# A change to a kernel

A Trainium2 kernel in Tile for eight cores. Each change is traced through the code before it is run; then its result is given, and at the end why.

## The inputs

From the reference program:

~~~python
D_MODEL = 1024
BATCH = 1
SEQ = 2048
DEPTH = 1
N_MIXERS = 4
EXPAND = 2
EXP_WIDTH = EXPAND * D_MODEL
CHUNK = 128
GM_HEADS = 8
GM_HEAD_DIM = EXP_WIDTH // GM_HEADS
CONV_WIDTH = 31
SHORT_CONV_WIDTH = 3
POOL_WINDOWS = (2, 4, 8, 16)
POOL_GROUP = EXP_WIDTH // len(POOL_WINDOWS)
EPS = 1e-6
N_GM = (DEPTH + 3) // N_MIXERS
N_CV = (DEPTH + 2) // N_MIXERS
N_SC = (DEPTH + 1) // N_MIXERS
N_PL = DEPTH // N_MIXERS
kernel_name = "hybrid_interleaved_conv_pool_gmlp_encoder"
_first_inputs = setup_float32
_narrow_inputs = setup_float32
~~~

The reference program's inputs, by name, type and shape, before any split over the cores:

~~~text
x: bfloat16 [1, 2048, 1024]
c: bfloat16 [1, 1024]
norm_g: bfloat16 [1, 1024]
ada_w: bfloat16 [1, 1024, 3072]
ada_b: bfloat16 [1, 3072]
gm_w_in: bfloat16 [1, 1024, 6144]
gm_ln_g: bfloat16 [1, 2048]
gm_ln_b: bfloat16 [1, 2048]
gm_sp_w: bfloat16 [1, 8, 128, 128]
gm_sp_b: bfloat16 [1, 8, 128]
gm_w_out: bfloat16 [1, 2048, 1024]
cv_w_in: bfloat16 [0, 1024, 6144]
cv_dw_w: bfloat16 [0, 31, 2048]
cv_dw_b: bfloat16 [0, 2048]
cv_ln_g: bfloat16 [0, 2048]
cv_ln_b: bfloat16 [0, 2048]
cv_w_out: bfloat16 [0, 2048, 1024]
sc_w_in: bfloat16 [0, 1024, 8192]
sc_conv_w: bfloat16 [0, 3, 2048]
sc_w_out: bfloat16 [0, 2048, 1024]
pl_w_in: bfloat16 [0, 1024, 4096]
pl_w: bfloat16 [0, 4, 512, 512]
pl_b: bfloat16 [0, 4, 512]
pl_scale: bfloat16 [0, 2048]
pl_w_out: bfloat16 [0, 2048, 1024]
final_g: bfloat16 [1024]
~~~

## The kernel

This version passes the check below.

~~~python
import concourse.bass as bass
from concourse import mybir
from concourse.libnrt import PhysicalAddress
from concourse.masks import make_identity
from concourse.replica_groups import get_dma_mask_from_physical, logical_to_physical_core_id
BF = mybir.dt.bfloat16
F32 = mybir.dt.float32
ACT = mybir.ActivationFunctionType
ALU = mybir.AluOpType
ENG = mybir.EngineType
ALL8 = ("core_a", "core_b", "hbm")
EPS = 1e-6
R = 32
G = 128 // R
N = 1024 // G
NP = 256 // R
def input_shard_spec():
    return {"x": (None, ALL8, None)}
def kernel(tc, ins, outs):
    nc = tc.nc
    out = outs[0]
    out2 = out[0] if len(out.shape) == 3 else out
    x = ins["x"][0]
    w_in = ins["gm_w_in"][0]
    w_out = ins["gm_w_out"][0]
    sp_w = ins["gm_sp_w"][0]
    ada_w = ins["ada_w"][0].rearrange("(k p) n -> p k n", p=128)
    ada_b = ins["ada_b"].rearrange("o (k p) -> (o k) p", p=128)
    def rows128(name):
        return ins[name].rearrange("o (k p) -> (o k) p", p=128)
    with (
        tc.sbuf_pool(name="cst", bufs=1) as cst,
        tc.sbuf_pool(name="wts", bufs=1) as wts,
        tc.sbuf_pool(name="act", bufs=1) as act,
        tc.sbuf_pool(name="tmp", bufs=3) as tmp,
        tc.psum_pool(name="ps", bufs=1) as ps,
        tc.manual_schedule(engines={ENG.PE, ENG.DVE, ENG.Activation, ENG.Pool, ENG.SP}),
    ):
        nc.scalar.preload_act_table(ACT.Silu)
        x_sb = [cst.tile([128, 1024], BF, name=f"x{t}", tag=f"x{t}") for t in range(2)]
        nc.sync.dma_start(out=x_sb[0][:], in_=x[0:128, :])
        nc.sync.dma_start(out=x_sb[1][:, 0:512], in_=x[128:256, 0:512])
        crow = cst.tile([8, 128], BF, name="crow")
        nc.sync.dma_start(out=crow[:], in_=rows128("c"))
        vec = cst.tile([42, 128], BF, name="vec")
        nc.sync.dma_start(out=vec[0:8, :], in_=rows128("norm_g"))
        nc.gpsimd.dma_start(out=vec[10:26, :], in_=rows128("gm_ln_g"))
        nc.gpsimd.dma_start(out=vec[26:42, :], in_=rows128("gm_ln_b"))
        pid_sp = nc.sync.partition_id()
        pid = nc.scalar.partition_id()
        ada_sb = [cst.tile([128, 4, 256], BF, name=f"ada{i}") for i in range(2)]
        for i in range(2):
            nc.scalar.dma_start(
                out=ada_sb[i][:], in_=ada_w[:, i * 4:(i + 1) * 4, bass.ds(pid * 256, 256)]
            )
        nc.scalar.dma_start(out=vec[8:10, :], in_=ada_b[bass.ds(pid * 2, 2), :])
        nc.scalar.dma_start(out=x_sb[1][:, 512:1024], in_=x[128:256, 512:1024])
        warm = cst.tile([128, 512], BF, name="warm")
        nc.vector.memset(warm[:], 0.0)
        mhalf = cst.tile([128, 2], F32, name="mhalf")
        nc.vector.memset(mhalf[:], -0.5)
        ones = cst.tile([128, 128], BF, name="ones")
        nc.vector.memset(ones[:], 1.0)
        epst = cst.tile([128, 1], F32, name="epst")
        nc.vector.memset(epst[:], EPS)
        ident = cst.tile([128, 128], BF, name="ident")
        make_identity(nc, ident[:])
        w4 = [wts.tile([128, 2, 512], BF, name=f"w4_{i}") for i in range(4)]
        w_sb = [
            None if j == 4 else wts.tile([128, 8, 512], BF, name=f"w{j}", tag=f"w{j}")
            for j in range(12)
        ]
        def w_src(j):
            return w_in[:, j * 512:(j + 1) * 512].rearrange("(k p) n -> p k n", p=128)
        spw_sb = cst.tile([64, 8, 256], BF, name="spw_sb", tag="spw")
        nc.sync.dma_start(
            out=spw_sb[:], in_=sp_w.rearrange("h (a two) q -> a h (two q)", two=2)
        )
        for i in range(1):
            nc.sync.dma_start(out=w4[i][:], in_=w_src(4)[:, 2 * i:2 * i + 2, :])
        mine = cst.tile([128, 2], F32, name="mine")
        every = cst.tile([128, 8, 2], F32, name="every")
        gmine = cst.tile([128, 1], F32, name="gmine")
        gevery = cst.tile([128, 8, 1], F32, name="gevery")
        rec = [cst.tile([128, 8, N], BF, name=f"rec{q}") for q in range(NP)]
        gv = [act.tile([128, 2048], BF, name=f"gv{t}") for t in range(2)]
        def warmup(n):
            for _ in range(n):
                d_ps = ps.tile([128, 512], F32, name="d_ps", tag="mm", bufs=4)
                nc.tensor.matmul(d_ps[:], lhsT=warm[:, 0:128], rhs=warm[:], start=True, stop=True)
        with tc.collective(
            replica_groups=[list(range(8))], shared_outs=[every[:], gevery[:]], sems=2,
        ) as cc:
            ss = cst.tile([128, 6], F32, name="ss")
            def square_act(t, lo, hi, col):
                nc.scalar.activation(
                    out=gv[0][:, t * 1024 + lo:t * 1024 + hi], in_=x_sb[t][:, lo:hi],
                    func=ACT.Square, scale=1.0 / 32, accum_out=ss[:, col:col + 1],
                )
            def square_dve(t, lo, hi, col):
                nc.vector.scalar_tensor_tensor(
                    gv[1][:, t * 1024 + lo:t * 1024 + hi], x_sb[t][:, lo:hi], 1.0 / 1024,
                    x_sb[t][:, lo:hi], op0=ALU.mult, op1=ALU.mult, accum_out=ss[:, col:col + 1],
                )
            rs = cst.tile([128, 2], F32, name="rs")
            dg = [cst.tile([128, 128], BF, name=f"dg{t}") for t in range(2)]
            square_act(0, 512, 1024, 0)
            square_dve(0, 0, 512, 1)
            square_dve(1, 0, 512, 2)
            nc.vector.scalar_tensor_tensor(
                rs[:, 0:1], ss[:, 0:1], EPS, ss[:, 1:2], op0=ALU.add, op1=ALU.add
            )
            nc.vector.tensor_scalar(ss[:, 5:6], ss[:, 2:3], EPS, None, op0=ALU.add)
            nc.gpsimd.tensor_tensor(rs[:, 0:1], rs[:, 0:1], mhalf[:, 0:1], op=ALU.pow)
            warmup(7)
            ct_ps = ps.tile([128, 8], BF, name="ct_ps", tag="mm", bufs=4)
            nc.tensor.transpose(ct_ps[:], crow[:], ident[0:8, 0:8])
            cact = cst.tile([128, 8], BF, name="cact")
            nc.scalar.activation(out=cact[:], in_=ct_ps[:], func=ACT.Silu)
            nc.scalar.preload_act_table(ACT.Gelu_apprx_tanh)
            warmup(3)
            vt_ps = ps.tile([128, 10], BF, name="vt_ps", tag="mm", bufs=4)
            nc.tensor.transpose(vt_ps[:], vec[0:10, :], ident[0:10, 0:10])
            cols = cst.tile([128, 10], F32, name="cols")
            nc.vector.tensor_copy(out=cols[:], in_=vt_ps[:])
            mod_ps = ps.tile([128, 2], F32, name="mod_ps", tag="mm", bufs=4)
            for k in range(8):
                for j in range(2):
                    go = nc.tensor.matmul(
                        mod_ps[:, j:j + 1],
                        lhsT=ada_sb[k // 4][:, k % 4, j * 128:(j + 1) * 128],
                        rhs=cact[:, k:k + 1], start=(k == 0 and j == 0), stop=(k == 7),
                        skip_group_check=True,
                    )
            nc.vector.tensor_scalar(dg[0][:], ident[:], rs[:, 0:1], None, op0=ALU.mult)
            nc.vector.tensor_tensor(mine[:], mod_ps[:], cols[:, 8:10], op=ALU.add)
            inc = cc.remote_dma_broadcast_einops(
                every[:], mine[:], remote_sem=cc.sems[0], repeat="R p f -> S p R f"
            )
            cc.wait_inc(cc.sems[0], inc, acquire=[every[:]])
            mod = every[:].rearrange("p r f -> p (r f)")
            square_act(1, 768, 1024, 3)
            square_dve(1, 512, 768, 4)
            nc.vector.scalar_tensor_tensor(
                rs[:, 1:2], ss[:, 4:5], ss[:, 5:6], ss[:, 3:4], op0=ALU.add, op1=ALU.add
            )
            nc.gpsimd.tensor_tensor(rs[:, 1:2], rs[:, 1:2], mhalf[:, 1:2], op=ALU.pow)
            nc.vector.tensor_scalar(dg[1][:], ident[:], rs[:, 1:2], None, op0=ALU.mult)
            xt = []
            for k2 in range(4):
                xt.append(ps.tile([128, 2, 256], F32, name="xt", tag=("sp", "acc")[k2 // 2], bufs=2))
            def normalise(t):
                for k in range(8):
                    nc.tensor.matmul(
                        xt[k % 2 + k // 4 * 2][:, k // 2 % 2, t * 128:(t + 1) * 128],
                        lhsT=x_sb[t][:, k * 128:(k + 1) * 128], rhs=dg[t][:], start=True, stop=True,
                    )
            normalise(0)
            spT = cst.tile([128, 8, 128], BF, name="spT")
            lcols = cst.tile([128, 42], F32, name="lcols")
            st_ps = ps.tile([128, 8, 128], BF, name="st_ps", tag="mm", bufs=4)
            for h in range(8):
                for b in range(2):
                    nc.tensor.transpose(
                        st_ps[:, h, b * 64:(b + 1) * 64],
                        spw_sb[:, h, b * 128:(b + 1) * 128], ident[0:64, 0:64],
                    )
            lt_ps = ps.tile([128, 42], BF, name="lt_ps", tag="mm", bufs=4)
            nc.tensor.transpose(lt_ps[:], vec[:], ident[0:42, 0:42])
            normalise(1)
            def gated(inst, after=None):
                tc.add_manual_dep(
                    inst.ins, (after or go).ins.name,
                    mybir.DependencyInfo(mybir.DependencyClass.Sync, mybir.DependencyReason.DATA),
                    reason="short messages go ahead of the bulk loads",
                )
            def load_w(j, half):
                ks = slice(half * 4, half * 4 + 4)
                gated(nc.sync.dma_start(out=w_sb[j][:, ks, :], in_=w_src(j)[:, ks, :]))
            for i in range(1, 4):
                gated(nc.sync.dma_start(out=w4[i][:], in_=w_src(4)[:, 2 * i:2 * i + 2, :]))
            load_w(5, 0)
            load_w(5, 1)
            load_w(6, 0)
            spb = cst.tile([128, 1024], BF, name="spb")
            gated(nc.sync.dma_start(
                out=spb[:], in_=ins["gm_sp_b"].rearrange("o h p -> (o h p)").partition_broadcast(128)))
            adag = cst.tile([128, 8, 128], BF, name="adag")
            gated(nc.sync.dma_start(out=adag[:], in_=ada_w[:, :, bass.ds(pid_sp * 128 + 2048, 128)]))
            grow = cst.tile([1, 128], BF, name="grow")
            gated(nc.sync.dma_start(out=grow[:], in_=ada_b[bass.ds(pid_sp + 16, 1), :]))
            load_w(6, 1)
            load_w(7, 0)
            load_w(7, 1)
            scl = cst.tile([128, 8], F32, name="scl")
            nc.vector.scalar_tensor_tensor(
                scl[:], mod[:, 8:16], 1.0, cols[:, 0:8], op0=ALU.add, op1=ALU.mult
            )
            hT = []
            for k in range(8):
                h = cst.tile([128, 256], BF, name=f"h{k}")
                src = xt[k % 2 + k // 4 * 2][:, k // 2 % 2, :]
                if k == 0:
                    for t in range(2):
                        sl = slice(t * 128, (t + 1) * 128)
                        nc.vector.tensor_scalar(
                            h[:, sl], src[:, sl], scl[:, k:k + 1], mod[:, k:k + 1],
                            op0=ALU.mult, op1=ALU.add,
                        )
                elif k % 2 == 0:
                    nc.vector.tensor_scalar(
                        h[:], src, scl[:, k:k + 1], mod[:, k:k + 1], op0=ALU.mult, op1=ALU.add
                    )
                else:
                    nc.scalar.activation(
                        out=h[:], in_=src, func=ACT.Identity, scale=scl[:, k:k + 1], bias=mod[:, k:k + 1]
                    )
                hT.append(h)
            nc.vector.tensor_copy(out=lcols[:], in_=lt_ps[:])
            nc.vector.tensor_copy(
                out=spT[:].rearrange("q h (a two) -> q h two a", two=2),
                in_=st_ps[:].rearrange("q h (two a) -> q h two a", two=2),
            )
            A = cst.tile([128, 16, 128], BF, name="A")
            def affine2():
                for b in range(2):
                    r_ps = ps.tile([128, 4, 128], F32, name="r_ps", tag="sp", bufs=2)
                    nc.tensor.matmul(
                        r_ps[:].rearrange("p h q -> p (h q)"), lhsT=ones[:],
                        rhs=spT[:, b * 4:(b + 1) * 4, :].rearrange("p h q -> p (h q)"),
                        start=True, stop=True,
                    )
                    for i in range(b * 8, b * 8 + 8):
                        nc.vector.scalar_tensor_tensor(
                            A[:, i, :], r_ps[:, i // 2 - b * 4, :], lcols[:, 26 + i:27 + i],
                            spb[:, (i // 2) * 128:(i // 2 + 1) * 128], op0=ALU.mult, op1=ALU.add,
                        )
            gm_done = []
            def gate_exchange():
                gm_ps = ps.tile([128, 1], F32, name="gm_ps", tag="acc", bufs=2)
                for k in range(8):
                    nc.tensor.matmul(
                        gm_ps[:], lhsT=adag[:, k, :], rhs=cact[:, k:k + 1],
                        start=(k == 0), stop=False,
                    )
                gm_done.append(nc.tensor.matmul(
                    gm_ps[:], lhsT=grow[:], rhs=ones[0:1, 0:1], start=False, stop=True
                ))
                nc.scalar.copy(out=gmine[:], in_=gm_ps[:])
                inc = cc.remote_dma_broadcast_einops(
                    gevery[:], gmine[:], remote_sem=cc.sems[1], repeat="R p f -> S p R f"
                )
                cc.wait_inc(cc.sems[1], inc, acquire=[gevery[:]])
            pm = cst.tile([128, 128], F32, name="pm")
            pmv = pm[:].rearrange("p (g r) -> p g r", r=R)
            idv = ident[:].rearrange("p (g r) -> p g r", r=R)
            psel = cst.tile([128, R], F32, name="psel")
            nc.gpsimd.tensor_copy(out=psel[:], in_=idv[:, 0, :])
            for g in range(1, G):
                nc.gpsimd.tensor_tensor(psel[:], psel[:], idv[:, g, :], op=ALU.add)
            for g in range(G):
                nc.gpsimd.tensor_copy(out=pmv[:, g, :], in_=psel[:])
            st = [act.tile([128, 4, 6], F32, name=f"st{t}") for t in range(2)]
            vhat = [act.tile([128, 2048], BF, name=f"vh{t}") for t in range(2)]
            rv = act.tile([128, 2], F32, name="rv")
            mv = [act.tile([128, 2], F32, name=f"mv{t}") for t in range(2)]
            for j in range(4):
                v_ps = [ps.tile([128, 512], F32, name="v_ps", tag="mm", bufs=4) for t in range(2)]
                for k in range(8):
                    for t in range(2):
                        nc.tensor.matmul(
                            v_ps[t][:], lhsT=hT[k][:, t * 128:(t + 1) * 128],
                            rhs=w4[k // 2][:, k % 2, :] if j == 0 else w_sb[4 + j][:, k, :],
                            start=(k == 0), stop=(k == 7),
                        )
                    if j == 2 and k == 1:
                        gate_exchange()
                        for jj in (0, 1, 2, 3, 8, 9, 10, 11):
                            gated(nc.sync.dma_start(out=w_sb[jj][:], in_=w_src(jj)), gm_done[0])
                for t in range(2):
                    sl = slice(j * 512, (j + 1) * 512)
                    nc.scalar.activation(out=gv[t][:, sl], in_=v_ps[t][:], func=ACT.Gelu_apprx_tanh)
                    nc.vector.bn_stats(out=st[t][:, j, :], in_=gv[t][:, sl])
                if j == 1:
                    affine2()
            for t in range(2):
                nc.vector.bn_aggr(out=mv[t][:], in_=st[t][:].rearrange("p a b -> p (a b)"))
                nc.vector.tensor_scalar(rv[:, t:t + 1], mv[t][:, 1:2], EPS, None, op0=ALU.add)
            nc.gpsimd.tensor_tensor(rv[:], rv[:], mhalf[:], op=ALU.pow)
            for t in range(2):
                nc.vector.tensor_scalar(
                    vhat[t][:], gv[t][:], mv[t][:, 0:1], rv[:, t:t + 1],
                    op0=ALU.subtract, op1=ALU.mult,
                )
        wo_sb = []
        for j in range(4):
            w = wts.tile([128, 4, 1024], BF, name=f"wo{j}", tag=f"w{4 + j}")
            gated(nc.sync.dma_start(
                out=w[:], in_=w_out[j * 512:(j + 1) * 512, :].rearrange("(k p) n -> p k n", p=128)
            ))
            wo_sb.append(w)
        fgq = cst.tile([128, N], BF, name="fgq")
        xqh = [
            cst.tile([128, NP // 2, N], BF, name="xq0", tag="x0"),
            cst.tile([128, NP // 2 - 1, N], BF, name="xq1"),
        ]
        for t in range(2):
            xr = x[t * 128:(t + 1) * 128, :].rearrange("(q r) (g n) -> g r q n", r=R, g=G)
            for g in range(G):
                pr = slice(g * R, (g + 1) * R)
                if t == 0:
                    gated(nc.sync.dma_start(
                        out=fgq[pr, :],
                        in_=ins["final_g"][g * N:(g + 1) * N].partition_broadcast(R)))
                gated(nc.sync.dma_start(
                    out=xqh[t][pr, :, :], in_=xr[g][:, 0:xqh[t].shape[1], :]))
        with tc.collective(
            replica_groups=[list(range(8))],
            shared_outs=[t[:] for t in rec], sems=NP,
        ) as cc:
            uT, uv = {}, {}
            def spatial(i):
                s_ps = ps.tile([128, 2, 128], F32, name="s_ps", tag="sp", bufs=2)
                for n in range(2):
                    nc.tensor.matmul(
                        s_ps[:, n, :], lhsT=vhat[n][:, i * 128:(i + 1) * 128],
                        rhs=spT[:, i // 2, :], start=True, stop=True,
                    )
                vs = tmp.tile([128, 2, 128], BF, name="vs")
                nc.vector.scalar_tensor_tensor(
                    vs[:], s_ps[:], lcols[:, 10 + i:11 + i],
                    A[:, i:i + 1, :].to_broadcast([128, 2, 128]), op0=ALU.mult, op1=ALU.add,
                )
                p = act.tile([128, 256], BF, name=f"uv{i}")
                nc.vector.tensor_tensor(
                    p[:], uT.pop(i)[:], vs[:].rearrange("p a b -> p (a b)"), op=ALU.mult
                )
                uv[i] = p
            def proj(i, w, func, dst):
                u_ps = ps.tile([128, 256], F32, name="u_ps", tag="mm", bufs=4)
                c0 = (i % 4) * 128
                for k in range(8):
                    nc.tensor.matmul(
                        u_ps[:], lhsT=w[:, k, c0:c0 + 128], rhs=hT[k][:],
                        start=(k == 0), stop=(k == 7),
                    )
                nc.scalar.activation(out=dst[:], in_=u_ps[:], func=func)
            diag = cst.tile([128, 8, 128], BF, name="diag", tag="spw")
            for k in range(8):
                nc.gpsimd.tensor_scalar(
                    diag[:, k, :], ident[:], gevery[:, k, :], None, op0=ALU.mult
                )
            LAG = 5
            for i in range(16):
                uT[i] = tmp.tile([128, 256], BF, name="uT", bufs=LAG + 2)
                proj(i, w_sb[i // 4], ACT.Gelu_apprx_tanh, uT[i])
                if i >= LAG:
                    spatial(i - LAG)
            gT = []
            for i in range(16):
                sz = tmp.tile([128, 256], BF, name="sz")
                proj(i, w_sb[8 + i // 4], ACT.Silu, sz)
                if i < LAG:
                    spatial(16 - LAG + i)
                g = uv[i]
                nc.vector.tensor_tensor(g[:], uv[i][:], sz[:], op=ALU.mult)
                gT.append(g)
                if i == 3:
                    gate = cst.tile([128, 1024], BF, name="gate")
                    dflat = diag[:].rearrange("p k q -> p (k q)")
                    for b in range(2):
                        sl = slice(b * 512, (b + 1) * 512)
                        g_ps = ps.tile([128, 512], F32, name="g_ps", tag="acc", bufs=2)
                        nc.tensor.matmul(
                            g_ps[:], lhsT=ones[:], rhs=dflat[:, sl], start=True, stop=True
                        )
                        nc.vector.tensor_copy(out=gate[:, sl], in_=g_ps[:])
                for c in {4: (0,), 5: (1,), 6: (2, 3), 7: (4,), 8: (5,), 9: (6, 7), 10: (8,),
                          11: (9,), 12: (10,), 13: (11, 12), 14: (13,), 15: (14, 15)}.get(i, ()):
                    w = wo_sb[c // 4][:, c % 4, :]
                    nc.vector.tensor_tensor(w, w, gate[:], op=ALU.mult)
            outv = out2.rearrange("(s q r) (g n) -> q g r s n", s=8, q=NP, g=G)
            nc.scalar.preload_act_table(ACT.Sqrt)
            state = {}
            LAST = NP - 1
            def total_of(q):
                sq = state[q][1]
                tot = ps.tile([128, 1], F32, name="tot", tag="sp", bufs=2)
                for g in range(G):
                    cs = slice(g * R, (g + 1) * R)
                    nc.tensor.matmul(
                        tot[cs, :], lhsT=pm[:, cs], rhs=sq[:], start=True, stop=True,
                        tile_position=(0, g * R),
                    )
                rms = tmp.tile([128, 1], F32, name="rms")
                nc.scalar.activation(
                    out=rms[:], in_=tot[:], func=ACT.Sqrt, scale=1.0 / 1024, bias=epst[:]
                )
                state[q] = (state[q][0], rms)
            def scale_out(q):
                r, rms = state[q]
                rp = tmp.tile([128, 1], F32, name="rp")
                nc.vector.reciprocal(rp[:], rms[:])
                nc.vector.tensor_scalar(rec[q][:, 0, :], r[:], rp[:], None, op0=ALU.mult)
            o_ps = {}
            def project(q, i):
                if q not in o_ps:
                    tag, bufs = (("acc", 2), ("acc", 2), ("mm", 4))[q % 3]
                    o_ps[q] = ps.tile([128, N], F32, name="o_ps", tag=tag, bufs=bufs)
                    if q == LAST:
                        rows = slice(q * R % 128, q * R % 128 + R)
                        for g in range(G):
                            nc.tensor.matmul(
                                o_ps[q][g * R:(g + 1) * R, :], lhsT=ident[:, rows],
                                rhs=x_sb[1][:, g * N:(g + 1) * N],
                                start=True, stop=False, tile_position=(0, g * R),
                            )
                for g in range(G):
                    nc.tensor.matmul(
                        o_ps[q][g * R:(g + 1) * R, :],
                        lhsT=gT[i][:, q * R:(q + 1) * R],
                        rhs=wo_sb[i // 4][:, i % 4, g * N:(g + 1) * N],
                        start=(i == 0 and q < LAST), stop=(i == 15), tile_position=(0, g * R),
                    )
            for q in range(2):
                for i in range(12):
                    project(q, i)
            for q in range(NP):
                for i in range(12 if q < 2 else 0, 16):
                    project(q, i)
                    if q == 2 and i == 7:
                        total_of(0)
                        scale_out(0)
                    if q > 1 and i == (13 if q == 2 else 9 if q < LAST else 8):
                        total_of(q - 1)
                        if q > 2:
                            scale_out(q - 1)
                if q < LAST:
                    r = tmp.tile([128, N], F32, name="r", bufs=2)
                    nc.vector.tensor_tensor(
                        r[:], o_ps[q][:], xqh[q * 2 // NP][:, q % (NP // 2), :], op=ALU.add
                    )
                else:
                    r = o_ps[q]
                if q == 2:
                    scale_out(q - 1)
                sq = tmp.tile([128, 1], F32, name="sq")
                junk2 = tmp.tile([128, N], BF, name="junk2", bufs=1)
                nc.scalar.activation(out=junk2[:], in_=r[:], func=ACT.Square, accum_out=sq[:])
                rf = tmp.tile([128, N], F32, name="rf", bufs=2)
                nc.vector.tensor_tensor(rf[:], r[:], fgq[:], op=ALU.mult)
                state[q] = (rf, sq)
            total_of(NP - 1)
            scale_out(NP - 1)
            for arm in tc.SwitchCoreId([ENG.Pool, ENG.SP], n=256):
                rank = arm.logical % 8
                if rank == 0:
                    cc.wait_entry_barrier(synchronizes=[rec[0][:]])
                    total = sum(
                        get_dma_mask_from_physical(
                            logical_to_physical_core_id(arm.logical + s, arm.node_id_4),
                            arm.pa.phys,
                        ).bit_count()
                        for s in range(1, 8)
                    )
                    for q in range(NP):
                        cc.wait_inc(cc.sems[q], total, acquire=[rec[q][:]])
                        for g in range(G):
                            nc.sync.dma_start(out=outv[q, g], in_=rec[q][g * R:(g + 1) * R, :, :])
                else:
                    tgt = logical_to_physical_core_id(arm.logical - rank, arm.node_id_4)
                    pa = PhysicalAddress.from_phys(tgt)
                    for q in range(NP):
                        cc.remote_dma(
                            rec[q][:, rank, :], rec[q][:, 0, :], remote_sem=cc.sems[q],
                            pid=pa.pnc, routing_id=pa.rid,
                            dma_engine_mask=get_dma_mask_from_physical(arm.pa.phys, tgt),
                        )
~~~

## The check

Each version is built for the chip and then run in the instruction-level simulator with its race detector on. The run must end, and the outputs must be finite and agree with the reference within bounds. A version can fail by a data race, a semaphore race, a deadlock, NaN or inf, wrong values, a read of memory that it has not written, or a refusal by the build. The simulator fills memory that was never written with NaN and refuses most reads of bytes that still belong to an earlier tile. Tile gives a tile its slot at its first write; tiles of one tag take their slots in the order in which the code first writes them, while other ready work may be reordered; a deadlock over slots is found when the kernel is built.

## Change 1, to the kernel above

~~~diff
--- before.py
+++ after.py
@@ -118,21 +118,25 @@
             cact = cst.tile([128, 8], BF, name="cact")
             nc.scalar.activation(out=cact[:], in_=ct_ps[:], func=ACT.Silu)
             nc.scalar.preload_act_table(ACT.Gelu_apprx_tanh)
-            warmup(3)
+            nc.vector.tensor_scalar(dg[0][:], ident[:], rs[:, 0:1], None, op0=ALU.mult)
+            warmup(2)
+            mod_ps = ps.tile([128, 2], F32, name="mod_ps", tag="mm", bufs=4)
+            def matvec(half):
+                for k in range(half * 4, half * 4 + 4):
+                    for j in range(2):
+                        last = nc.tensor.matmul(
+                            mod_ps[:, j:j + 1],
+                            lhsT=ada_sb[k // 4][:, k % 4, j * 128:(j + 1) * 128],
+                            rhs=cact[:, k:k + 1], start=(k == 0 and j == 0), stop=(k == 7),
+                            skip_group_check=True,
+                        )
+                return last
+            matvec(0)
             vt_ps = ps.tile([128, 10], BF, name="vt_ps", tag="mm", bufs=4)
-            nc.tensor.transpose(vt_ps[:], vec[0:10, :], ident[0:10, 0:10])
+            go1 = nc.tensor.transpose(vt_ps[:], vec[0:10, :], ident[0:10, 0:10])
             cols = cst.tile([128, 10], F32, name="cols")
             nc.vector.tensor_copy(out=cols[:], in_=vt_ps[:])
-            mod_ps = ps.tile([128, 2], F32, name="mod_ps", tag="mm", bufs=4)
-            for k in range(8):
-                for j in range(2):
-                    go = nc.tensor.matmul(
-                        mod_ps[:, j:j + 1],
-                        lhsT=ada_sb[k // 4][:, k % 4, j * 128:(j + 1) * 128],
-                        rhs=cact[:, k:k + 1], start=(k == 0 and j == 0), stop=(k == 7),
-                        skip_group_check=True,
-                    )
-            nc.vector.tensor_scalar(dg[0][:], ident[:], rs[:, 0:1], None, op0=ALU.mult)
+            go = matvec(1)
             nc.vector.tensor_tensor(mine[:], mod_ps[:], cols[:, 8:10], op=ALU.add)
             inc = cc.remote_dma_broadcast_einops(
                 every[:], mine[:], remote_sem=cc.sems[0], repeat="R p f -> S p R f"
@@ -145,14 +149,14 @@
                 rs[:, 1:2], ss[:, 4:5], ss[:, 5:6], ss[:, 3:4], op0=ALU.add, op1=ALU.add
             )
             nc.gpsimd.tensor_tensor(rs[:, 1:2], rs[:, 1:2], mhalf[:, 1:2], op=ALU.pow)
-            nc.vector.tensor_scalar(dg[1][:], ident[:], rs[:, 1:2], None, op0=ALU.mult)
-            xt = []
-            for k2 in range(4):
-                xt.append(ps.tile([128, 2, 256], F32, name="xt", tag=("sp", "acc")[k2 // 2], bufs=2))
+            xt = [
+                [ps.tile([128, 4, 128], F32, name="xt", tag=("sp", "acc")[t], bufs=2) for _ in range(2)]
+                for t in range(2)
+            ]
             def normalise(t):
                 for k in range(8):
                     nc.tensor.matmul(
-                        xt[k % 2 + k // 4 * 2][:, k // 2 % 2, t * 128:(t + 1) * 128],
+                        xt[t][k % 2][:, k // 2, :],
                         lhsT=x_sb[t][:, k * 128:(k + 1) * 128], rhs=dg[t][:], start=True, stop=True,
                     )
             normalise(0)
@@ -167,7 +171,6 @@
                     )
             lt_ps = ps.tile([128, 42], BF, name="lt_ps", tag="mm", bufs=4)
             nc.tensor.transpose(lt_ps[:], vec[:], ident[0:42, 0:42])
-            normalise(1)
             def gated(inst, after=None):
                 tc.add_manual_dep(
                     inst.ins, (after or go).ins.name,
@@ -178,7 +181,10 @@
                 ks = slice(half * 4, half * 4 + 4)
                 gated(nc.sync.dma_start(out=w_sb[j][:, ks, :], in_=w_src(j)[:, ks, :]))
             for i in range(1, 4):
-                gated(nc.sync.dma_start(out=w4[i][:], in_=w_src(4)[:, 2 * i:2 * i + 2, :]))
+                gated(
+                    nc.sync.dma_start(out=w4[i][:], in_=w_src(4)[:, 2 * i:2 * i + 2, :]),
+                    go1 if i == 1 else go,
+                )
             load_w(5, 0)
             load_w(5, 1)
             load_w(6, 0)
@@ -196,26 +202,24 @@
             nc.vector.scalar_tensor_tensor(
                 scl[:], mod[:, 8:16], 1.0, cols[:, 0:8], op0=ALU.add, op1=ALU.mult
             )
-            hT = []
-            for k in range(8):
-                h = cst.tile([128, 256], BF, name=f"h{k}")
-                src = xt[k % 2 + k // 4 * 2][:, k // 2 % 2, :]
-                if k == 0:
-                    for t in range(2):
-                        sl = slice(t * 128, (t + 1) * 128)
-                        nc.vector.tensor_scalar(
-                            h[:, sl], src[:, sl], scl[:, k:k + 1], mod[:, k:k + 1],
-                            op0=ALU.mult, op1=ALU.add,
-                        )
-                elif k % 2 == 0:
+            hT = [cst.tile([128, 256], BF, name=f"h{k}") for k in range(8)]
+            def modulate(t, k):
+                dst = hT[k][:, t * 128:(t + 1) * 128]
+                src = xt[t][k % 2][:, k // 2, :]
+                if k % 2 == 0:
                     nc.vector.tensor_scalar(
-                        h[:], src, scl[:, k:k + 1], mod[:, k:k + 1], op0=ALU.mult, op1=ALU.add
+                        dst, src, scl[:, k:k + 1], mod[:, k:k + 1], op0=ALU.mult, op1=ALU.add
                     )
                 else:
                     nc.scalar.activation(
-                        out=h[:], in_=src, func=ACT.Identity, scale=scl[:, k:k + 1], bias=mod[:, k:k + 1]
-                    )
-                hT.append(h)
+                        out=dst, in_=src, func=ACT.Identity, scale=scl[:, k:k + 1], bias=mod[:, k:k + 1]
+                    )
+            modulate(0, 0)
+            modulate(0, 1)
+            nc.vector.tensor_scalar(dg[1][:], ident[:], rs[:, 1:2], None, op0=ALU.mult)
+            for t, k0 in ((0, 2), (1, 0), (1, 2), (0, 4), (1, 4), (0, 6), (1, 6)):
+                modulate(t, k0)
+                modulate(t, k0 + 1)
             nc.vector.tensor_copy(out=lcols[:], in_=lt_ps[:])
             nc.vector.tensor_copy(
                 out=spT[:].rearrange("q h (a two) -> q h two a", two=2),
@@ -266,14 +270,18 @@
             mv = [act.tile([128, 2], F32, name=f"mv{t}") for t in range(2)]
             for j in range(4):
                 v_ps = [ps.tile([128, 512], F32, name="v_ps", tag="mm", bufs=4) for t in range(2)]
-                for k in range(8):
-                    for t in range(2):
-                        nc.tensor.matmul(
-                            v_ps[t][:], lhsT=hT[k][:, t * 128:(t + 1) * 128],
-                            rhs=w4[k // 2][:, k % 2, :] if j == 0 else w_sb[4 + j][:, k, :],
-                            start=(k == 0), stop=(k == 7),
-                        )
-                    if j == 2 and k == 1:
+                order = [(k, t) for k in range(8) for t in range(2)]
+                if j == 0:
+                    order[:4] = [(0, 0), (1, 0), (0, 1), (1, 1)]
+                for n, (k, t) in enumerate(order):
+                    if j == 0 and n == 2:
+                        normalise(1)
+                    nc.tensor.matmul(
+                        v_ps[t][:], lhsT=hT[k][:, t * 128:(t + 1) * 128],
+                        rhs=w4[k // 2][:, k % 2, :] if j == 0 else w_sb[4 + j][:, k, :],
+                        start=(k == 0), stop=(k == 7),
+                    )
+                    if j == 2 and (k, t) == (1, 1):
                         gate_exchange()
                         for jj in (0, 1, 2, 3, 8, 9, 10, 11):
                             gated(nc.sync.dma_start(out=w_sb[jj][:], in_=w_src(jj)), gm_done[0])
~~~

### Trace

1. Inventory, in the diff's order.
- Hunk 1: the `dg[0]` scaling moves up before the mat-vec, `warmup(3)` becomes `warmup(2)`, and `mod_ps` is first written before `vt_ps`. The sixteen mat-vec matmuls are split by `matvec(0)` and `matvec(1)` around the `vec` transpose. `go1` is new and `go` is the last mat-vec matmul.
- Hunk 2: the `dg[1]` write leaves its place. The `xt` tiles become `xt[t][k % 2]` of shape [128, 4, 128], with tag "sp" for t=0 and "acc" for t=1.
- Hunk 3: `normalise(1)` leaves its place after the `lt_ps` transpose.
- Hunk 4: the `w4[1]` load is gated on `go1` instead of `go`.
- Hunk 5: `hT` is allocated up front, `modulate(t, k)` replaces the loop, and the `dg[1]` write comes after two modulates.
- Hunk 6: the matmul order of j=0 changes and `normalise(1)` is emitted inside it at n=2.

2. Hunk 1, accumulation. `matvec(0)` covers k=0..3 from `ada_sb[0]` and `matvec(1)` covers k=4..7 from `ada_sb[1]`. Does the transpose in between spoil the open group? `start` is true only for k=0, j=0. The Trainium skill's PSUM page says such a matmul clears the bits of its whole bank in the quadrants written, so column 1 at k=0 finds clear bits and overwrites. The transpose writes `vt_ps`, another tile in another "mm" slot, so the bits of `mod_ps` survive. The sum holds.

3. Hunk 1, slots of "mm" with `bufs=4`. Seven `d_ps`, `ct_ps`, two `d_ps`, `mod_ps`, `vt_ps`, `st_ps` and `lt_ps` are first written in that order. The `v_ps` pair of j=0 comes next and likely takes the slots of `mod_ps` and `vt_ps`, whose readers are `mine` and `cols`, both on DVE well before. The pair of j=1 likely takes the slots of `st_ps` and `lt_ps`, freed by the `spT` and `lcols` copies on DVE. No cycle arises from this order alone.

4. Hunk 1, operands. The moved `dg[0]` line reads `ident` and `rs[:, 0:1]`; the latter is written by `nc.gpsimd.tensor_tensor(rs[:, 0:1], rs[:, 0:1], mhalf[:, 0:1], op=ALU.pow)` earlier in the code. On DVE it now precedes `cols`, which only waits longer. `cols` needs the transpose, which needs `matvec(0)` on PE and nothing of DVE's later work. `mine` still reads `mod_ps` after `go = matvec(1)`.

5. Hunk 4. `gated(..., go1 if i == 1 else go)` passes an instruction that exists, and `(after or go).ins.name` takes it. `go` is assigned before any call of `gated`. The SP queue meets an earlier condition first, so no wait turns backwards.

6. Hunk 2, shapes. [128, 4, 128] F32 is 2048 bytes per partition, one bank. k=0..7 maps to tile k%2 and slice k//2: k=0 to (0, 0), k=3 to (1, 1), k=7 to (1, 3). All eight places of each t are distinct. Each matmul has `start=True, stop=True`, so clearing bits of a neighbouring slice loses no data. "sp" and "acc" have two slots each, so all four tiles fit, and with four "mm" banks the total remains eight.

7. Hunk 5, the first modulates. `modulate(0, 0)` reads `xt[0][0][:, 0, :]` on DVE and `modulate(0, 1)` reads `xt[0][1][:, 0, :]` on ScalarE. Both slices are written by `normalise(0)`, emitted earlier with `dg[0]`. `scl` and `mod` are ready before them. The `dg[1]` write follows, with its `rs[:, 1:2]` already computed. These are closed.

8. Hunk 5, the loop by hand. The first trip is (0, 2): `modulate(0, 2)` and `modulate(0, 3)` read slice 1 of `xt[0]`, written. The second trip is (1, 0): `modulate(1, 0)` reads `xt[1][0][:, 0, :]`, and `modulate(1, 1)` reads `xt[1][1][:, 0, :]`. Who writes those bytes before this read? The only writer of `xt[1]` is `normalise(1)`. Its old call after the `lt_ps` transpose is deleted in hunk 3.

9. Following the remaining call: `if j == 0 and n == 2: normalise(1)` stands in the `v_ps` loop, emitted after `affine2`, `gate_exchange` and `psel` are set up, hence after every trip of the modulate loop. The last trip, (1, 6), reads slices 3 of `xt[1]` also before that point. So eight reads of `xt[1]`, four on DVE and four on ScalarE, are issued to Tile before the eight writes.

10. Does the separate PE queue rescue this? On PE the place looks deliberate: two matmuls of t=0, then `normalise(1)`, then t=1. But dependences are tracked from the access history as instructions are traced. At `modulate(1, 0)` that history holds no write of `xt[1][0]`, so no wait on PE is made. The later `normalise(1)` gets a write-after-read wait on the modulates instead, the reverse of what is wanted. `tc.manual_schedule` names the engines whose order is kept; nothing printed makes a traced read wait for a write traced later.

11. What then is read? A tile gets its slot at its first write, so `xt[1][0]` owns no written "acc" bytes at its read. No earlier "acc" tile exists either; `gm_ps`, `g_ps` and `o_ps` come later. The bytes are unwritten and NaN-filled, and reading them is the failure itself. If the reader instead were held for the slot, `normalise(1)` would wait for the modulates and they for it, which would be a cycle; how the builder treats a read of a slotless tile is not in the printed lines.

12. Hunk 6, the rest. `order[:4] = [(0, 0), (1, 0), (0, 1), (1, 1)]` permutes the original four pairs, so each t still starts at k=0 and stops at k=7. For j=2, `(k, t) == (1, 1)` falls after both t of k=1, the old place of `gate_exchange()`. `hT[k][:, 128:256]` is written by `modulate(1, k)` by trace order, so the t=1 matmuls do wait for it, but what it holds comes from the unwritten PSUM.

13. Weighing. Hunks 1, 2 and 4 and the reordering of j=0 hold. The certain fault is the eight modulates for t=1, which are traced before the only write of `xt[1]`, on every schedule. The forecast is a read of unwritten PSUM; a slot cycle or a NaN report would be other forms of the same fault and rank below it.

Verdict before the run: it reads memory that it has not written, or goes out of bounds (chance of passing: 4 in 100).

### Result

The version read memory that it had not written, or went out of bounds.

~~~text
concourse.bass_interp.WorkerFailure: Worker process crashed during simulation: 1 (exit code 1), 2 (exit code 1), 5 (exit code 1), 6 (exit code 1), 7 (exit code 1), 8 (exit code 1)
Worker 1 raised RuntimeError: Attempt to read data for psum tensor xt_245 (id: 16) accessed memory that's uninitialized
(The other workers' errors are in this exception's `raised`, and on stderr.)
~~~

## Why change 1 failed

Another version passed the same check. Against the failing version:

~~~diff
--- before.py
+++ after.py
@@ -217,7 +217,17 @@
             modulate(0, 0)
             modulate(0, 1)
             nc.vector.tensor_scalar(dg[1][:], ident[:], rs[:, 1:2], None, op0=ALU.mult)
-            for t, k0 in ((0, 2), (1, 0), (1, 2), (0, 4), (1, 4), (0, 6), (1, 6)):
+            v_first = [ps.tile([128, 512], F32, name="v_ps", tag="mm", bufs=4) for t in range(2)]
+            def v_mm(v_ps, j, k, t):
+                nc.tensor.matmul(
+                    v_ps[t][:], lhsT=hT[k][:, t * 128:(t + 1) * 128],
+                    rhs=w4[k // 2][:, k % 2, :] if j == 0 else w_sb[4 + j][:, k, :],
+                    start=(k == 0), stop=(k == 7),
+                )
+            for k in range(2):
+                v_mm(v_first, 0, k, 0)
+            normalise(1)
+            for t, k0 in ((1, 0), (0, 2), (1, 2), (0, 4), (1, 4), (0, 6), (1, 6)):
                 modulate(t, k0)
                 modulate(t, k0 + 1)
             nc.vector.tensor_copy(out=lcols[:], in_=lt_ps[:])
@@ -269,18 +279,15 @@
             rv = act.tile([128, 2], F32, name="rv")
             mv = [act.tile([128, 2], F32, name=f"mv{t}") for t in range(2)]
             for j in range(4):
-                v_ps = [ps.tile([128, 512], F32, name="v_ps", tag="mm", bufs=4) for t in range(2)]
+                if j == 0:
+                    v_ps = v_first
+                else:
+                    v_ps = [ps.tile([128, 512], F32, name="v_ps", tag="mm", bufs=4) for t in range(2)]
                 order = [(k, t) for k in range(8) for t in range(2)]
                 if j == 0:
-                    order[:4] = [(0, 0), (1, 0), (0, 1), (1, 1)]
-                for n, (k, t) in enumerate(order):
-                    if j == 0 and n == 2:
-                        normalise(1)
-                    nc.tensor.matmul(
-                        v_ps[t][:], lhsT=hT[k][:, t * 128:(t + 1) * 128],
-                        rhs=w4[k // 2][:, k % 2, :] if j == 0 else w_sb[4 + j][:, k, :],
-                        start=(k == 0), stop=(k == 7),
-                    )
+                    order[:4] = [(0, 1), (1, 1)]
+                for k, t in order:
+                    v_mm(v_ps, j, k, t)
                     if j == 2 and (k, t) == (1, 1):
                         gate_exchange()
                         for jj in (0, 1, 2, 3, 8, 9, 10, 11):
~~~

The result is a read of `xt[1]` before its only writer. Change 1 deletes the call of `normalise(1)` after the `lt_ps` transpose and calls it only inside the j=0 loop of `v_ps` matmuls (`if j == 0 and n == 2:`). The trips `(1, 0), (1, 2), (1, 4), (1, 6)` of the modulate loop stand earlier and make eight reads of `xt[1]`. When `modulate(1, 0)` is traced, no write of that tile is recorded, so it waits for none; the later `normalise(1)` can only be ordered behind the reads. The message names a PSUM tensor `xt_245` as uninitialized, not the reading instruction; likely it is `xt[1][0]`, read by `modulate(1, 0)`, or its twin.

The deciding rule is the check's: a version fails by reading memory that it has not written, so the write must stand before the traced read. In the earlier passing kernel the call preceded the loop that reads `xt`.

The repair issues two `v_mm` matmuls on `v_first`, calls `normalise(1)` right after them, behind the `dg[1]` write and before the loop, and removes the late call. That cures the order. The results on a chip would be wrong too: the Trainium skill's PSUM page says nothing resets PSUM between kernels of one process, so the t=1 half of `hT` would come from whatever was left there; this was not run on a chip.

The trace in hindsight. Steps 8 and 9 decided it: the deleted call leaves `normalise(1)` after all seven trips, with eight reads (four DVE, four ScalarE) ahead of the eight writes. The order of first writes in step 3 and the eight banks of step 6 recount correctly. The result settles the doubt of step 11: the build did not refuse with a slot cycle, and the read itself was reported. Step 10 leaned on a guess that `tc.manual_schedule` keeps the named engines' order; the finding does not need it. The trace named no second fault.

To carry over. When a producer call is moved into a later loop, list in written order every read of each tile it fills and check that the call still stands before the first; an apt place on the producer's own engine queue does not order it before those reads.
